# A change to a kernel

A Trainium2 kernel in raw Bass. Each change is traced through the code before it is run; then its result is given, and at the end why.

## The inputs

From the reference program:

~~~python
D_MODEL = 1024
BATCH = 1
SEQ = 256
DEPTH = 1
CHUNK = 64
D_SSM = D_MODEL // 2
SSM_GROUP = 16
N_GROUPS = D_SSM // SSM_GROUP
STATE = 64
N_HEADS = 8
HEAD_DIM = 64
D_ATTN = N_HEADS * HEAD_DIM
D_IN = D_SSM + 3 * D_ATTN
D_FF = 4 * D_MODEL
Q_BLOCK = 128
EPS = 1e-6
DT_MIN = 1e-3
DT_MAX = 1e-1
DEPTH_2 = 2
MLA_HEADS = 8
MLA_NOPE = 64
MLA_ROPE = 32
MLA_V = 64
MLA_Q_RANK = 256
MLA_KV_RANK = 128
NSA_HEADS = 8
NSA_KV_HEADS = 2
NSA_HPG = NSA_HEADS // NSA_KV_HEADS
NSA_HD = 64
NSA_ROT = NSA_HD // 4
L_CMP = 32
S_CMP = 16
CMP_HIDDEN = 128
L_SLC = 64
N_SEL = 16
WINDOW = 512
ROPE_THETA = 500000.0
D_FF_2 = 2816
ALPHA = (2 * DEPTH_2) ** 0.25
BETA = (8 * DEPTH_2) ** -0.25
LN_EPS = 1e-5
RMS_EPS = 1e-6
NEG = -1e30
BIG = 1e30
SPLITS = (MLA_Q_RANK, MLA_KV_RANK, MLA_ROPE, NSA_HEADS * NSA_HD, 6 * NSA_KV_HEADS * NSA_HD, 3 * NSA_HEADS, D_MODEL, D_MODEL)
D_IN_2 = sum(SPLITS)
_drawn_inputs = setup_inputs
def setup_inputs(seed=0):
    out = dict(first_inputs(seed))
    for name, value in second_inputs(seed + 1).items():
        if name != "x":
            out[name + "_2"] = value
    return out
def setup_inputs(seed=0):
    import zlib
    import numpy as np
    out = dict(_drawn_inputs(seed))
    spreads = {}
    factors = {'norm_mix': 5.144,
     'A_re': 64.0,
     'A_im': 3.159,
     'log_dt': 3.368,
     'B_re': 4.492,
     'B_im': 4.495,
     'C_re': 4.512,
     'C_im': 4.514,
     'b_glu': 8.0,
     'b_gate': 8.0,
     'norm_mlp': 3.25,
     'norm_final': 2.691,
     'q_norm_g_2': 8.0,
     'kv_norm_g_2': 8.0,
     'cmp_pe_k_2': 8.0,
     'cmp_k_w1_2': 3.432,
     'cmp_k_b1_2': 37.444,
     'cmp_k_w2_2': 3.366,
     'cmp_pe_v_2': 6.732,
     'cmp_v_b1_2': 8.0}
    for name, (base, spread) in spreads.items():
        noise = np.random.default_rng([zlib.crc32(name.encode()), seed]).standard_normal(out[name].shape)
        drawn = base * np.exp(spread * noise) if base else spread * noise
        out[name] = __import__('jax').numpy.asarray(drawn.astype(out[name].dtype))
    for name, factor in factors.items():
        out[name] = (out[name] * factor).astype(out[name].dtype)
    return out
~~~

## The kernel

This version passes the check below. Parts that the changes do not touch are left out, as marked.

~~~python
from contextlib import ExitStack
import numpy as np
import concourse.bass as bass
from concourse import mybir
F32 = mybir.dt.float32
F32R = mybir.dt.float32r
BF16 = mybir.dt.bfloat16
ALU = mybir.AluOpType
ACT = mybir.ActivationFunctionType
AX = mybir.AxisListType
P = 128
T = 256
NTT = T // P
D = 1024
KD = D // P
# ... lines 16 to 19 left out
STATES = 64
NG = 32
ST = NG * STATES // P
# ... lines 23 to 25 left out
SLAB = 2048
WCOLS = SLAB // KD
# ... lines 28 to 53 left out
for _name, _rows in (("norm_mix", 8), ("norm_mlp", 8), ("norm_final", 8), ("D_skip", 4), ("b_glu", 4),
# ... lines 55 to 57 left out
ROWS1 = _n
# ... lines 59 to 61 left out
                     ("ln_f2_b", 8), ("q_norm_g", 2), ("kv_norm_g", 1), ("cmp_k_b1", 1), ("cmp_v_b1", 1),
                     ("cmp_pe_k", 16), ("cmp_pe_v", 16)):
    ROW2[_name] = _n
    _n += _rows
# ... lines 66 to 72 stand in the diff
        ang = np.arange(T, dtype=np.float32)[:, None] * inv[None, :].astype(np.float32)
        cos, sin = np.cos(ang).astype(np.float32), np.sin(ang).astype(np.float32)
        c, s = np.ones((rows, T), np.float32), np.zeros((rows, T), np.float32)
        perm = np.zeros((rows, rows), np.float32)
        half = rot // 2
# ... lines 78 to 91 left out
def plan():
    slabs, used, last = [], [0, 0, 0, 0], [1, 2]
    def oldest():
        return 3 - sum(last)
    def add(what, part, slot=None):
# ... lines 97 to 162 left out
def hybrid_ssm_attention_kernel(nc, a, out):
    slabs, where = plan()
    for n, (_, _, slot, _u) in enumerate(slabs):
# ... lines 166 to 168 left out
    loads_so_far, total = [], [0, 0, 0, 0]
    for what, part, slot, _u in slabs:
        total[slot] += num_loads(what, part)
        loads_so_far.append(total[slot])
    with ExitStack() as ctx:
        def sb(name, shape, dt=F32):
            return ctx.enter_context(nc.sbuf_tensor(name, shape, dt))
        def sem(name):
            return ctx.enter_context(nc.semaphore(name))
        banks = ctx.enter_context(nc.psum_tensor("bank", [P, 8, 512], F32))
        bank = [banks[:, i, :] for i in range(8)]
        raw = sb("raw", [P, 4, SLAB])
        wh = sb("wh", [P, 4, SLAB], F32R)
        wl = sb("wl", [P, 4, SLAB], F32R)
        res = sb("res", [P, KD, T])
        tmp = sb("tmp", [P, KD, T])
        sq = sb("sq", [P, KD, T])
        u_parts = sb("u_parts", [P, KD, 2, T], F32R)
        uh, ul = u_parts[:, :, 0, :], u_parts[:, :, 1, :]
# ... lines 188 to 203 left out
        vec1 = sb("vec1", [P, ROWS1])
        vec2 = sb("vec2", [P, LAYERS, ROWS2])
        cmp_w2 = sb("cmp_w2", [P, LAYERS, 2, 2, HD])
        ident = sb("ident", [P, P])
        identb = sb("identb", [P, P], BF16)
        causal = sb("causal", [P, P], BF16)
        earlier = sb("earlier", [P, P], BF16)
# ... lines 211 to 226 left out
        raw_full = [sem(f"raw_full{i}") for i in range(4)]
        rounded = [sem(f"rounded{i}") for i in range(4)]
        split = [sem(f"split{i}") for i in range(4)]
        used = [sem(f"used{i}") for i in range(4)]
        dve_chain, act_chain, pool_chain = sem("dve_chain"), sem("act_chain"), sem("pool_chain")
        dve_n, act_n, pool_n = [0], [0], [0]
# ... lines 233 to 238 left out
        tr_ready = sem("tr_ready")
# ... lines 240 to 245 left out
        norm_out = sem("norm_out")
        norm_v = sem("norm_v")
        small_h, small_out = sem("small_h"), sem("small_out")
        tok_half = sem("tok_half")
        tok_stats = sem("tok_stats")
        tok_root = sem("tok_root")
        tok_scale = sem("tok_scale")
# ... lines 253 to 258 stand in the diff
        bank_zero = sem("bank_zero")
        seeded = sem("seeded")
        ffn_act = sem("ffn_act")
        gate_half, gate_sum = sem("gate_half"), sem("gate_sum")
# ... lines 263 to 270 left out
        def chain(eng, count, s, ins):
            count[0] += 1
            ins.then_inc(s, 1)
            eng.wait_ge(s, count[0])
        def slab_view(buf, slot, kt, c):
            return buf[:, slot, 0:kt * c].rearrange("p (k c) -> p k c", c=c)
# ... lines 277 to 280 left out
        def slab_loads(what, part, slot):
            def one(w_cols, kt, c):
                return [(slab_view(raw, slot, kt, c), w_cols)]
# ... lines 284 to 336 left out
        def sp_slab(sp, n, part=None, more=0):
            what, p0, slot, u = slabs[n]
            part = p0 if part is None else part
            if not (isinstance(more, int) and u + more == 0):
                sp.wait_ge(split[slot], more + u)
            for dst, src in slab_loads(what, part, slot):
                sp.dma_start(dst, src).then_inc(raw_full[slot], 16)
# ... lines 344 to 366 left out
        def act_round(act, n, more=0):
            what, part, slot, u = slabs[n]
            act.wait_ge(raw_full[slot], more * 16 + 16 * loads_so_far[n])
            if not (isinstance(more, int) and u + more == 0):
                act.wait_ge(used[slot], more + u)
            for src, dst in zip(slab_pieces(raw, n, False), slab_pieces(wh, n, True)):
                ins = act.copy(dst, src)
            ins.then_inc(rounded[slot], 1)
        def dve_split(dve, n, more=0):
            what, part, slot, u = slabs[n]
            dve.wait_ge(rounded[slot], more + u + 1)
            for src, upper, dst in zip(slab_pieces(raw, n, False), slab_pieces(wh, n, True), slab_pieces(wl, n, True)):
                ins = dve.tensor_tensor(dst, src, upper.bitcast(F32), ALU.subtract)
            ins.then_inc(split[slot], 1)
        def act_round_half(act, n, j):
            _w, _p, slot, u = slabs[n]
            if j == 0:
                act.wait_ge(raw_full[slot], 16 * loads_so_far[n])
                act.wait_ge(used[slot], u)
            c = slice(j * SLAB // 2, (j + 1) * SLAB // 2)
            ins = act.copy(wh[:, slot, c], raw[:, slot, c])
            if j == 1:
                ins.then_inc(rounded[slot], 1)
        def dve_split_quarter(dve, n, j):
            _w, _p, slot, u = slabs[n]
            if j == 0:
                dve.wait_ge(rounded[slot], u + 1)
# ... lines 394 to 396 left out
            if j == 3:
                ins.then_inc(split[slot], 1)
        def pe_slab(pe, n, more=0):
            slot, u = slabs[n][2:]
            pe.wait_ge(split[slot], more + u + 1)
            return slot
        def mm3(pe, o, wa, wb, xa, xb, start, stop, swap=False):
            for n, (w, x) in enumerate(((wa, xa), (wa, xb), (wb, xa))):
                if swap:
                    w, x = x, w
                mm = pe.matmul(o, w, x, start=start and n == 0, stop=stop and n == 2, skip_group_check=True)
            return mm
        zeros_t = zero_w[:, :].rearrange("p (a c) -> p a c", a=1).to_broadcast([P, T // P, P])
        def zero_bank(pe, b):
            for c in range(2):
                mm = pe.matmul(bank[b][:, c * T:(c + 1) * T], zero_w[:, :], zeros_t, start=c == 0, stop=True,
                               skip_group_check=True)
# ... lines 414 to 420 left out
        def rows_pe(pe, slot, b0, xh, xl, k0, j):
# ... lines 422 to 425 left out
            mm.then_inc(used[slot], 1)
        def rows_two(pe, b0, j, wait_a, wait_b):
# ... lines 428 to 435 left out
            mm.then_inc(used[slot_a], 1)
# ... lines 437 to 439 left out
            rows_part(pe, slot_b, b0, *b, 1, 1).then_inc(used[slot_b], 1)
        def ffn_pe(pe, n0, iters, has_up, ih0, j):
            per = 3 if has_up else 2
            net = net_index(j)
            def up_half(n, more, b, by_tile=False, turn=None):
# ... lines 445 to 460 left out
                mm.then_inc(used[slot], 1)
# ... lines 462 to 553 left out
        def seed(act, j, b0, scale, tt):
            if b0 == 4:
                act.wait_ge(bank_zero, (j - 1) // 3 + 1)
            else:
                act.wait_ge(norm_out, parts_count(j - 1, 1, 1))
# ... lines 559 to 563 left out
        def ffn_act_engine(act, n0, iters, has_up, ih0, j, scale):
            net = net_index(j)
            def epilogue(what, n, i, more, between=None):
# ... lines 567 to 569 left out
                if what == "up" and isinstance(i, int) and i == iters - 1:
                    act.wait_ge(tile_done, net + 1)
                    act.copy(up_z[:, 0, :], bank[6][:, T:2 * T]).then_inc(tile_half, 1)
                    act.wait_ge(used[slot], more + u + 1)
                    act.copy(up_z[:, 1, :], bank[7][:, T:2 * T]).then_inc(up_half_out, 1)
                    return
                if not has_up and isinstance(i, int) and i == iters - 1:
                    act.wait_ge(hid_ready, i + ih0)
                    act.wait_ge(tile_done, net + 1)
                    act.copy(gate_z[:, 0, :], bank[4][:, T:2 * T]).then_inc(tile_half, 1)
                    between()
                    act.wait_ge(used[slot], more + u + 1)
                    act.copy(gate_z[:, 1, :], bank[5][:, T:2 * T]).then_inc(gate_half, 1)
                    return
                act.wait_ge(used[slot], more + u + 1)
                if what == "up":
                    act.copy(up_z, halves(6)[1]).then_inc(up_half_out, 1)
# ... lines 587 to 590 left out
                act.copy(gate_z, halves(b)[1]).then_inc(gate_half, 1)
# ... lines 592 to 598 left out
            def round_product(b):
                act.wait_ge(hid_turned, net + 1)
                act.copy(hh[:, :, :], two(bank[b])).then_inc(hid_step, 1)
# ... lines 602 to 623 left out
        def ffn_dve_engine(dve, n0, iters, has_up, ih0, j):
            net = net_index(j)
            def epilogue(what, n, i, more, between=None):
# ... lines 627 to 668 left out
                if has_up and isinstance(i, int) and i == iters - 1:
# ... lines 670 to 683 left out
                    dve.tensor_tensor(lastl[:, 1, :], hid[:, 1, :], lasth[:, 1, :].bitcast(F32), ALU.subtract).then_inc(hid_ready, 1)
# ... lines 685 to 691 left out
                else:
                    if what == "down":
                        slot, u = slabs[n][2:]
                        dve.wait_ge(used[slot], more + u + 1)
# ... lines 696 to 703 left out
                dve.tensor_tensor(xl, hid[:, :, :], xh.bitcast(F32), ALU.subtract).then_inc(hid_ready, 1)
            def lower_product(b):
                dve.wait_ge(hid_step, 2 * ih0 + 2)
                dve.tensor_tensor(hl[:, :, :], two(bank[b]), hh[:, :, :].bitcast(F32), ALU.subtract).then_inc(hid_ready, 1)
# ... lines 708 to 730 left out
        y_tok = sq[:, :, :].rearrange("p k t -> p (k t)").rearrange("p (a d) -> p a d", a=NTT)
        gain_t, bias_t = (tmp[:, :, :].rearrange("p k t -> p (k t)")[:, i * D:(i + 1) * D] for i in range(2))
        def feats(x, half):
            return x[:, half * 512:(half + 1) * 512].rearrange("p (a c) -> p a c", a=2)
# ... lines 735 to 746 stand in the diff
        for l in range(LAYERS):
            LAST_SLAB += [where[("fa", l)] + 3 * SLABS2 - 1, where[("out2", l)] + 3, where[("fb", l)] + 3 * SLABS2 - 1]
        def out_count(j, tt, half):
# ... lines 750 to 752 left out
        def turn_half(pe, j, tt):
            y = y_tok if j == 1 else res_tok
            for half in range(2):
                pe.wait_ge(tok_out, out_count(j, tt, half))
                for k in range(4 * half, 4 * half + 4):
                    mm = pe.matmul(bank[2 * tt + half][:, (k % 4) * P:(k % 4 + 1) * P], y[:, tt, k * P:(k + 1) * P],
                                   ident[:, :], is_transpose=True, start=k % 4 == 0, stop=True, skip_group_check=True)
                mm.then_inc(turned, 1)
        def big_act(act, j, next_round, eps):
            def round_half(tt):
                c = slice(tt * P, (tt + 1) * P)
                for half in range(2):
                    act.wait_ge(turned, 2 + out_count(j, tt, half))
                    act.copy(uh[:, 4 * half:4 * half + 4, c],
                             bank[2 * tt + half].rearrange("p (k t) -> p k t", k=4)).then_inc(norm_h, 1)
            act.activation(affine[:, 0, 1:2], quarter[:, 1:2], ACT.Sqrt)
            for tt in range(NTT):
# ... lines 770 to 774 left out
                if j == 1:
                    for half in range(2):
                        act.wait_ge(tok_out, out_count(j, tt, half))
                        act.copy(res_tok[:, tt, half * 512:(half + 1) * 512], z_sums(j, tt, half)).then_inc(res_copy_act, 1)
# ... lines 779 to 796 left out
        def big_out(dve, j, rms, tt):
# ... lines 798 to 800 left out
            for half in range(2):
# ... lines 802 to 808 left out
                if rms:
                    ins = dve.scalar_tensor_tensor(out=(y_tok if j == 1 else res_tok)[:, tt, c], in0=z_sums(j, tt, half),
                                                   scalar=affine[:, tt, 0:1], in1=gain_t[:, c], op0=ALU.mult, op1=ALU.mult)
                else:
                    ins = dve.scalar_tensor_tensor(out=res_tok[:, tt, c], in0=y_tok[:, tt, c], scalar=affine[:, tt, 0:1],
                                                   in1=bias_t[:, c], op0=ALU.mult, op1=ALU.add)
                ins.then_inc(tok_out, 1)
        def big_lower(dve, j, tt):
            c = slice(tt * P, (tt + 1) * P)
            for half in range(2):
                k = slice(4 * half, 4 * half + 4)
                dve.wait_ge(norm_h, out_count(j, tt, half))
                dve.tensor_tensor(ul[:, k, c], bank[2 * tt + half].rearrange("p (k t) -> p k t", k=4),
                                  uh[:, k, c].bitcast(F32), ALU.subtract).then_inc(norm_out, 1)
        def big_dve(dve, j, rms, next_split):
# ... lines 824 to 828 left out
                if tt == 0:
                    half_stats(dve, j, 1, 0)
                big_lower(dve, j, tt)
            dve_split(dve, next_split)
# ... lines 833 to 841 stand in the diff
                src = a[g] if j == 2 else a[g][0]
                sp.dma_start(gain_t, src.rearrange("(o d) -> o d", o=1).to_broadcast([P, D])).then_inc(gain_in, 16)
                return
# ... lines 845 to 854 left out
        def keep_clock(pe, n, b):
            for _ in range(n):
                pe.matmul(bank[b][:, 0:T], zero_w[:, :], zeros_t, start=True, stop=True, skip_group_check=True)
# ... lines 858 to 863 left out
        def norm_act(act, idx, tb, kt, scale, y, o_h, meanwhile=None):
# ... lines 865 to 868 left out
            for k in range(kt):
                act.wait_ge(scaled, tb + k + 1)
                act.copy(o_h(k), y(k)).then_inc(small_h, 1)
        def norm_dve(dve, idx, tb, kt, gain, y, o_h, o_l):
            dve.wait_ge(root_done, idx + 1)
            chain(dve, dve_n, dve_chain, dve.reciprocal(rstd[:, :], rstd[:, :]))
            for k in range(kt + 2):
# ... lines 876 to 878 left out
                if k >= 2:
                    dve.wait_ge(small_h, tb + k - 1)
                    dve.tensor_tensor(o_l(k - 2), y(k - 2), o_h(k - 2).bitcast(F32), ALU.subtract).then_inc(small_out, 1)
# ... lines 882 to 887 left out
        def v1(name):
            return lambda k: vec1[:, ROW1[name] + k:ROW1[name] + k + 1]
# ... lines 890 to 904 left out
        col = lambda i: cols1[:, i, :]
        (DT, ADT, TURNS, WHOLE, FRAC, DECAY, AFRAC, SIN1, COS1, ARE, AIM, INV, FRE, FIM, CT) = range(15)
# ... lines 907 to 927 left out
        def wait_used(eng, n):
            slot, c = used_by(n)
            eng.wait_ge(used[slot], c)
        def lin_pe(pe, n, b, ready=None, kt=KD, c=WCOLS, tiles=2, xa=tile_u, xb=tile_l, inc=True):
            slot = pe_slab(pe, n)
            order = [(f, k) for f in range(tiles) for k in range(kt)]
            if ready is not None:
                order.sort(key=lambda x: x[1])
            for f, k in order:
                if ready is not None and f == 0:
                    ready(k)
                mm = mm3(pe, bank[b + f // 2][:, (f % 2) * T:(f % 2 + 1) * T],
                         slab_view(wh, slot, kt, c)[:, k, f * P:(f + 1) * P],
                         slab_view(wl, slot, kt, c)[:, k, f * P:(f + 1) * P],
                         xa(k), xb(k), k == 0 and (f % 2 == 0 or ready is None), k == kt - 1)
            if inc:
                mm.then_inc(used[slot], 1)
            return mm
        def first_tokens(pe, n, b, j=None):
            slot = pe_slab(pe, n)
            w, v = slab_view(wh, slot, KD, WCOLS), slab_view(wl, slot, KD, WCOLS)
            for tt in range(NTT):
# ... lines 950 to 952 left out
                for k in range(KD):
                    if k % 4 == 0 and j is not None:
                        pe.wait_ge(norm_out, parts_count(j, tt, k // 4))
                    mm = mm3(pe, bank[b][:, tt * WCOLS:(tt + 1) * WCOLS], uh[:, k, c], ul[:, k, c], w[:, k, :], v[:, k, :],
                             k == 0, k == KD - 1)
            mm.then_inc(used[slot], 1)
        def pair_tokens(pe, n, b, j):
# ... lines 960 to 962 left out
            for tt in range(NTT):
                c = slice(tt * P, (tt + 1) * P)
                for k in range(KD):
                    if tt == 0 and k == 6:
                        turn_half(pe, j, 1)
                    if k % 4 == 0:
                        pe.wait_ge(norm_out, parts_count(j, tt, k // 4))
                    if tt + 1 < NTT or k + 1 < KD:
                        mm3(pe, two(bank[b + tt]), uh[:, k, c], ul[:, k, c], both(wh, k), both(wl, k), k == 0, k == KD - 1)
                for x, w in ((uh, wl), (ul, wh), (uh, wh)) if tt == NTT - 1 else ():
                    for i, s in enumerate((slot, LEAD)):
                        mm = pe.matmul(two(bank[b + tt])[:, i, :], x[:, KD - 1, c], w[:, s, (KD - 1) * WCOLS:KD * WCOLS],
                                       start=False, stop=True, skip_group_check=True)
                        if x is uh and w is wh:
                            mm.then_inc(used[s], 1)
        def lin_quarter(pe, n, b, j):
# ... lines 979 to 985 left out
            if j == 3:
                mm.then_inc(used[slot], 1)
# ... lines 988 to 1017 left out
        def b1_sp(sp):
            for tt in range(NTT):
                sp.dma_start(res_tok[:, tt, :], a["x"][0].rearrange("(a p) d -> p a d", p=P)[:, tt, :]).then_inc(x_in[tt], 16)
            for n in range(N_FFN1):
                if n == 1:
                    start_vectors(sp, list(ROW1)[5:])
                    sp.dma_start(small[0:ST, 0:2], a["log_dt"][0].rearrange("(s g) -> s g", g=2)).then_inc(vec_in, 16)
                if n == 3:
                    steps_and_c(sp)
                    b_load(sp, 0)
                if n == 4:
                    b_load(sp, 1)
                if n in (6, 7, 8):
# ... lines 1031 to 1036 stand in the diff
            sp.wait_ge(glu_l, 2)
            sp.wait_ge(av_done, HEADS)
            gain_loads(sp, BIG["mlp1"])
            sp.wait_ge(y_done, ST)
# ... lines 1041 to 1047 left out
        def pool_consts(pool):
            def link(ins):
                chain(pool, pool_n, pool_chain, ins)
            link(pool.memset(ident[:, :], 0.0))
            link(pool.affine_select(out=ident[:, :], in_=ident[:, :], compare_op=ALU.not_equal, fill=1.0, base=0,
                                    pattern=[[-1, P]], channel_multiplier=1))
            pool.tensor_copy(identb[:, :], ident[:, :]).then_inc(consts, 1)
# ... lines 1055 to 1073 left out
        def pool_cmp_consts(pool):
            def link(ins):
                chain(pool, pool_n, pool_chain, ins)
# ... lines 1077 to 1079 left out
                                        pattern=[[-1, KVH * N_CMP]], channel_multiplier=1))
            link(pool.memset(own_head[:, :, :], 1.0))
            link(pool.affine_select(out=own_head[:, :, :], in_=own_head[:, :, :], compare_op=ALU.is_ge, fill=0.0, base=0,
                                    pattern=[[-N_CMP, HPG], [-HPG * N_CMP, KVH]], channel_multiplier=1))
# ... lines 1084 to 1089 stand in the diff
                                          pattern=[[0, 2], [1, P]], channel_multiplier=-1)
            for h in range(HEADS):
                pool.wait_ge(ln_done, h + 1)
# ... lines 1093 to 1109 left out
        def b1_pe_start(pe):
            pe.wait_ge(vec_in, N_VEC)
            pe.transpose(bank[0][:, 0:ROWS1], rows_in[0:ROWS1, 0:P], ident[0:ROWS1, 0:ROWS1])
            pe.wait_ge(prep_dve, 1)
            pe.transpose(bank[0][:, 3 * P:3 * P + ST], rows_in[0:ST, 3 * P:4 * P], ident[0:ST, 0:ST]).then_inc(tr_ready, 1)
        def b1_pe_vec2(pe):
            pe.wait_ge(vec2_in, N_VEC2)
            for l in range(LAYERS):
                mm = pe.transpose(bank[7][:, P * l:P * l + ROWS2], rows_later[0:ROWS2, P * l:P * (l + 1)],
                                  ident[0:ROWS2, 0:ROWS2])
            mm.then_inc(vec2_t, 1)
        def b1_dve_start(dve):
            link = lambda ins: chain(dve, dve_n, dve_chain, ins)
# ... lines 1123 to 1133 left out
            for n, tt in enumerate((1, 0)):
# ... lines 1135 to 1137 left out
                dve.tensor_scalar(y_tok[:, tt, 512:], res_tok[:, tt, 512:], affine[:, tt, 0:1], None,
                                  ALU.mult).then_inc((y_dve, y_first)[n], (START_DVE, 1)[n])
            dve.wait_ge(vec_in, N_VEC)
# ... lines 1141 to 1151 stand in the diff
            lre, lim = vec1[:, ROW1["A_re"]:ROW1["A_re"] + ST], vec1[:, ROW1["A_im"]:ROW1["A_im"] + ST]
            link(dve.tensor_scalar(half_b[:, :], vec1[:, ROW1["b_gate"]:ROW1["b_gate"] + 2 * KD], 0.5, None, ALU.mult))
            dve.wait_ge(prep_act, 1)
            TT(col(ADT), lre, col(DT), ALU.mult)
            link(dve.scalar_tensor_tensor(out=col(TURNS), in0=lim, scalar=1.0 / (2 * PI), in1=col(DT), op0=ALU.mult, op1=ALU.mult))
            link(dve.tensor_scalar(col(WHOLE), col(TURNS), ROUND, ROUND, ALU.add, ALU.subtract))
            dve.tensor_tensor(col(FRAC), col(TURNS), col(WHOLE), ALU.subtract).then_inc(prep_dve, 1)
        def b1_dve_factors(dve):
            link = lambda ins: chain(dve, dve_n, dve_chain, ins)
            TT = lambda o, x, y, op: link(dve.tensor_tensor(o, x, y, op))
            lre, lim = vec1[:, ROW1["A_re"]:ROW1["A_re"] + ST], vec1[:, ROW1["A_im"]:ROW1["A_im"] + ST]
            dve.wait_ge(prep_act, 2)
            TT(col(ARE), col(DECAY), col(COS1), ALU.mult)
            link(dve.tensor_scalar(col(ARE), col(ARE), 1.0, None, ALU.subtract))
            TT(col(AIM), col(DECAY), col(SIN1), ALU.mult)
            TT(col(INV), lre, lre, ALU.mult)
            TT(col(CT), lim, lim, ALU.mult)
            TT(col(INV), col(INV), col(CT), ALU.add)
            link(dve.reciprocal(col(INV), col(INV)))
            TT(col(FRE), col(ARE), lre, ALU.mult)
            TT(col(CT), col(AIM), lim, ALU.mult)
            TT(col(FRE), col(FRE), col(CT), ALU.add)
            TT(col(FRE), col(FRE), col(INV), ALU.mult)
            TT(col(FIM), col(AIM), lre, ALU.mult)
            TT(col(CT), col(ARE), lim, ALU.mult)
# ... lines 1177 to 1233 left out
        def dve_phase(dve, i):
# ... lines 1235 to 1237 left out
            dve.tensor_tensor(s, s, c, ALU.subtract).then_inc(ph_ready, 1)
# ... lines 1239 to 1244 left out
        def pe_bu(pe, *tiles):
# ... lines 1246 to 1252 left out
            for part in range(2):
                for s in tiles:
                    i, j = s // 4, s % 4
                    r = slice(32 * j, 32 * j + 32)
                    mm = pe.matmul(bank[s % 2][:, part * T:(part + 1) * T], b_t[part][r, i, :], us[r, i, :], start=True, stop=True,
                                   skip_group_check=True)
# ... lines 1259 to 1300 left out
        def pe_z(pe, h):
# ... lines 1302 to 1310 left out
            pe.matmul(bank[b][:, T:T + P], kT[r, j, P:T], qT[r, j, P:T], start=False, stop=True,
                      skip_group_check=True).then_inc(z_done, 1)
        def pe_tri(pe, h):
# ... lines 1314 to 1318 left out
            for c in (0, T):
                mm = pe.matmul(bank[b][:, c:c + P], identb[:, :], earlier[:, :], start=False, stop=True,
                               skip_group_check=True)
            mm.then_inc(tri_done, 1)
        def pe_av(pe, h):
# ... lines 1324 to 1331 left out
            pe.matmul(bank[6][r, 0:T], v_tok[:, 0, c], at_w[:, 0:T], start=True, stop=True, skip_group_check=True)
            pe.matmul(bank[6][r, P:T], v_tok[:, 1, c], at_w[:, T:T + P], start=False, stop=True,
                      skip_group_check=True).then_inc(av_done, 1)
        def act_softplus(act, h):
            link = lambda ins: chain(act, act_n, act_chain, ins)
# ... lines 1337 to 1349 left out
        def act_o(act, j):
            act.wait_ge(av_done, 2 * j + 2)
            act.copy(bh[:, KS + j, :], bank[6][:, 0:T]).then_inc(o_half, 1)
        def dve_o(dve, j):
            dve.wait_ge(o_half, j + 1)
            dve.tensor_tensor(bl[:, KS + j, :], bank[6][:, 0:T], bh[:, KS + j, :].bitcast(F32), ALU.subtract).then_inc(o_taken, 1)
# ... lines 1356 to 1368 stand in the diff
                    w, v = slab_view(wh, slot, KD, WCOLS)[:, k, :], slab_view(wl, slot, KD, WCOLS)[:, k, :]
                    if g in (6, 7):
                        mm = mm3(pe, o, uh[:, k, c], ul[:, k, c], w, v, f + k == 0, k == KD - 1)
                    else:
                        mm = mm3(pe, o, w[:, c], v[:, c], uh[:, k, :], ul[:, k, :], f + k == 0, k == KD - 1)
            if half != 0:
                mm.then_inc(used[slot], 1)
        def b1_pe(pe):
            pe.wait_ge(consts, 9)
            keep_clock(pe, KC0, 5)
            for g in range(2):
                if g == 0:
                    pe.wait_ge(y_act, START_ACT[0] + START_ACT[1])
                    pe.wait_ge(y_dve, START_DVE)
                    pe.wait_ge(y_first, 1)
                else:
# ... lines 1385 to 1393 stand in the diff
            pe_slab1(pe, 1)
            pe_slab1(pe, 2)
            pe_slab1(pe, 3)
# ... lines 1397 to 1456 left out
            pe.wait_ge(bu_free, ST)
            lin_pe(pe, N_UP1, 0, None, KS, 512, 4, *upper(KS))
            pe.wait_ge(w_exp, HEADS)
            lin_pe(pe, N_GLU, 2, lambda k: pe.wait_ge(gelu_l, k // 2 + 1), KS, DS, 4, *upper(0))
# ... lines 1461 to 1466 left out
            lin_pe(pe, N_UP1 + 3, 2, lambda k: pe.wait_ge(glu_l, k // 2 + 1), KS, 512, 4, *upper(0))
# ... lines 1468 to 1471 left out
        def pe_up_first(pe, n, half):
# ... lines 1473 to 1479 left out
            if half == 1:
                mm.then_inc(used[slot], 1)
# ... lines 1482 to 1501 left out
        def act_up(act, n0, r, q):
            p = q // 2
            if q % 2:
                for f in range(2):
                    k = 4 * p + 2 * f
                    act.wait_ge(merged_sum, 4 * r + 2 * p + f + 1)
                    act.copy(uh[:, k:k + 2, :], merged[:, k:k + 2, :]).then_inc(merged_h, 1)
# ... lines 1509 to 1515 left out
        def dve_merge(dve, r, p, read):
# ... lines 1517 to 1520 left out
            for f, k in enumerate(two_tiles):
                dve.wait_ge(merged_h, 4 * r + 2 * p + f + 1)
                dve.tensor_tensor(ul[:, k, :], merged[:, k, :], uh[:, k, :].bitcast(F32), ALU.subtract).then_inc(merged_l, 1)
# ... lines 1524 to 1528 left out
        def act_evict(act, g):
            wait_used(act, N_IN1 + g)
            b = bank[4 + g % 2]
            if g < 2:
                act.copy(us[:, 2 * g:2 * g + 2, :], two(b)).then_inc(lin_free[g % 2], 1)
# ... lines 1534 to 1542 left out
        def b1_act(act):
            link = lambda ins: chain(act, act_n, act_chain, ins)
# ... lines 1545 to 1548 left out
            link(act.activation(y_tok[:, 1, :], res_tok[:, 1, :], ACT.Square, scale=D ** -0.5, accum_out=moments[:, 1, 1:2]))
# ... lines 1550 to 1552 left out
            for n, tt in enumerate((1, 0)):
                act.wait_ge(tok_scale, n + 1)
                act.activation(y_tok[:, tt, 0:512], res_tok[:, tt, 0:512], ACT.Identity,
                               scale=affine[:, tt, 0:1]).then_inc(y_act, START_ACT[n])
            act.wait_ge(raw_full[0], 16)
            for half in range(2):
                c = slice(half * SLAB // 2, (half + 1) * SLAB // 2)
                act.copy(wh[:, 0, c], raw[:, 0, c]).then_inc((first_half, rounded[0])[half], 1)
# ... lines 1561 to 1571 stand in the diff
            act_evict(act, 0)
            act_round(act, 3)
            act.wait_ge(prep_dve, 3)
            act.activation(col(DECAY), col(ADT), ACT.Exp)
            link(act.activation(col(AFRAC), col(FRAC), ACT.Abs))
            act.activation(col(SIN1), col(FRAC), ACT.Sin, scale=2 * PI)
            act.activation(col(COS1), col(AFRAC), ACT.Sin, scale=-2 * PI, bias=quarter[:, 0:1]).then_inc(prep_act, 1)
# ... lines 1579 to 1638 left out
            for i in range(2):
                link(act.activation(us[:, 2 * i:2 * i + 2, :], us[:, 2 * i:2 * i + 2, :], ACT.Gelu_apprx_tanh))
                act.copy(bh[:, 2 * i:2 * i + 2, :], us[:, 2 * i:2 * i + 2, :]).then_inc(gelu_h, 1)
# ... lines 1642 to 1644 left out
            for f in range(KS):
                ins = act.activation(gated[:, f, :], bank[2 + f // 2][:, (f % 2) * T:(f % 2 + 1) * T], ACT.Sigmoid,
                                     bias=v1("b_glu")(f))
                if f % 2:
                    ins.then_inc(glu_sig, 1)
            for i in range(2):
                act.wait_ge(glu_y, i + 1)
                act.copy(bh[:, 2 * i:2 * i + 2, :], us[:, 2 * i:2 * i + 2, :]).then_inc(glu_h, 1)
# ... lines 1653 to 1661 left out
            big_act(act, 1, N_OUT1 + 5, 2)
            ffn_act_engine(act, N_FFN1, SLABS1, False, 0, 2, 0.5)
            big_act(act, 2, N_FFN1 + 2 * SLABS1 + 2, 1)
# ... lines 1665 to 1675 stand in the diff
            b1_dve_factors(dve)
            b1_dve_inputs(dve)
            dve_split(dve, 4)
# ... lines 1679 to 1721 left out
            for i in range(2):
                dve.wait_ge(gelu_h, i + 1)
                dve.tensor_tensor(bl[:, 2 * i:2 * i + 2, :], us[:, 2 * i:2 * i + 2, :], bh[:, 2 * i:2 * i + 2, :].bitcast(F32),
                                  ALU.subtract).then_inc(gelu_l, 1)
# ... lines 1726 to 1734 left out
            for i in range(2):
                dve.wait_ge(glu_h, i + 1)
                dve.tensor_tensor(bl[:, 2 * i:2 * i + 2, :], us[:, 2 * i:2 * i + 2, :], bh[:, 2 * i:2 * i + 2, :].bitcast(F32),
                                  ALU.subtract).then_inc(glu_l, 1)
# ... lines 1739 to 1819 left out
        def b2_sp(sp, l):
            if l == 0:
                sp.wait_ge(y_done, ST)
                sp.dma_start(tables[:, 0:4 * T + 2 * P], a["shape_tables"][:, 0:4 * T + 2 * P]).then_inc(rope_in, 16)
            b2_ffn_sp(sp, l, "fa")
            for n in range(where[("in2", l)] + 1, where[("fb", l)]):
                if n == where[("in2", l)] + 4:
                    sp.wait_ge(split[LEAD], slabs[where[("in2", l)]][3] + 1)
# ... lines 1828 to 1850 left out
        def pe_scores(pe, l, p):
# ... lines 1852 to 1854 left out
            for tt in range(NTT):
                c = unit_cols(tt)
                for e, (q_, k_, _v, _h, _w) in enumerate(pair):
                    pe.matmul(bank[e][:, c], q_(slice(tt * P, (tt + 1) * P)), k_(slice(0, (tt + 1) * P)), start=tt == 0, stop=True,
                              skip_group_check=True)
# ... lines 1860 to 1872 left out
        def pe_values(pe, l, p):
# ... lines 1874 to 1888 left out
            if w == 2:
                if p == HEADS // 2 + 1:
                    pe.wait_ge(ct_taken, l + 1)
                pe.matmul(bank[6][:, 0:T], v_blocks[:, pair[0][3], :], p_cmp_t, start=False, stop=True,
                          skip_group_check=True).then_inc(o_done, 2)
        def out_group(p):
            return p if p < HEADS // 2 else HEADS // 2 + (p - HEADS // 2) // 2
        def b2_pe(pe, l):
# ... lines 1897 to 1900 left out
            for i in range(6):
# ... lines 1902 to 1912 left out
                else:
# ... lines 1914 to 1921 left out
                    mm.then_inc(used[slot], 1)
# ... lines 1923 to 1946 left out
            mm.then_inc(used[slot], 1)
            pe_perm(pe, l, 3)
            pe.wait_ge(small_out, vt + 1)
            def cmp_hidden(i):
                pe.wait_ge(cmp_in[i], 16 * (l + 1))
                pe.wait_ge(x_sum, 2 * l + 2 - i)
                for k in range(16):
                    r = slice(32 * (k % 4), 32 * (k % 4) + 32)
                    mm = pe.matmul(cmp_sums(i)[r, :], x_f[i][:, k, :], cmp_w1[i][:, k, :], start=k < 4, stop=k >= 12,
                                   skip_group_check=True)
# ... lines 1957 to 1977 left out
            mm.then_inc(used[slot], 1)
# ... lines 1979 to 2049 left out
        def act_turned(act, l, p, e):
# ... lines 2051 to 2054 left out
            act.copy(probs_t[2 * (p % 2) + e], bank[2 + e][:, 0:ATT]).then_inc(t_taken, 1)
# ... lines 2056 to 2081 left out
        def b2_act(act, l):
# ... lines 2083 to 2089 left out
            act.copy(vsw, bank[5].rearrange("p (a w d) -> p a w d", a=NTT, w=2)).then_inc(v_read, 1)
            for i in range(6):
# ... lines 2092 to 2104 left out
                if i == 0:
                    act.copy(cq, two(b)).then_inc(norm_in, 2)
                    idx, tb = norms[("q", l)]
                    norm_squares(act, tb, 2, lambda k: cq[:, k, :])
                elif i == 1:
                    act.copy(ckv, b[:, 0:T]).then_inc(norm_in, 1)
                    act.activation(gn_f, b[32:56, T:2 * T], ACT.Tanh, scale=0.5).then_inc(gn_in, 1)
                    act.copy(kpe, b[0:ROPE_M, T:2 * T])
                    act.copy(kpe_rot, b[HD:QK_M, T:2 * T]).then_inc(lin2[1], 1)
# ... lines 2114 to 2121 left out
                elif i == 4:
                    act.copy(rope_raw[r % 2][:, 0, :], b[:, 0:T])
                    act.copy(vc, b[:, T:2 * T]).then_inc(lin2[0], 2)
                else:
                    act.copy(rope_raw[r % 2], two(b)).then_inc(lin2[1], 1)
# ... lines 2127 to 2134 left out
            act.copy(ctok[1], cmp_sums(1)).then_inc(ctok_in, 1)
            act.wait_ge(tok_done, l + 1)
            for tt in range(NTT):
                act.copy(vm[:, tt, :], bank[4 + tt][:, :]).then_inc(lin2[tt], 1)
            act.wait_ge(cmp_done, 2 * l + 2)
            act.copy(ctok[0], cmp_sums(0)).then_inc(ctok_in, 1)
# ... lines 2141 to 2149 left out
            for b in range(2):
                for e in range(2):
                    act.copy(km[0:HD, 4 * b + e:4 * b + e + 3:2, :], two(bank[b])[e * HD:(e + 1) * HD]).then_inc(km_k, 1)
# ... lines 2153 to 2157 left out
            for s in range(NP + 2):
# ... lines 2159 to 2168 left out
                if s >= 2 and group_ends(s - 2):
                    act.wait_ge(o_done, NU * l + 2 * (s - 1))
                    act.copy(bh[:, out_group(s - 2), :], bank[6][:, 0:T]).then_inc(o2_half, 1)
# ... lines 2172 to 2222 left out
        def b2_dve(dve, l):
# ... lines 2224 to 2289 left out
            dve.tensor_tensor(s3, s3, bc3(c_sums[:, 0, :]), ALU.subtract).then_inc(cs_shift, 1)
# ... lines 2291 to 2299 left out
            for s in range(NP + 2):
# ... lines 2301 to 2311 left out
                if s >= 2 and group_ends(s - 2):
                    dve.wait_ge(o2_half, 8 * l + out_group(s - 2) + 1)
                    dve.tensor_tensor(bl[:, out_group(s - 2), :], bank[6][:, 0:T], bh[:, out_group(s - 2), :].bitcast(F32),
                                      ALU.subtract).then_inc(o2_taken, 1)
# ... lines 2316 to 2404 left out
~~~

## The check

Each version is built for the chip and then run in the instruction-level simulator with its race detector on. The run must end, and the outputs must be finite and agree with the reference within bounds. A version can fail by a data race, a semaphore race, a deadlock, NaN or inf, wrong values, a read of memory that it has not written, or a refusal by the build. The simulator fills memory that was never written with NaN and refuses most reads of bytes that still belong to an earlier tile.

## Change 1, to the kernel above

~~~diff
--- before.py
+++ after.py
@@ -66,7 +66,7 @@
 ROWS2 = _n
 SLABS1 = FF1 // (2 * P)
 SLABS2 = FF2 // (2 * P)
-KC0, KC1, KC2 = 15, 8, 10
+KC0, KC1, KC2 = 15, 8, 5
 def shape_tables():
     def rope(rot, rows, at):
         inv = 1.0 / (np.float32(THETA) ** (np.arange(0, rot, 2, dtype=np.float32) / np.float32(rot)))
@@ -253,6 +253,7 @@
         tok_out = sem("tok_out")
         y_act, y_dve = sem("y_act"), sem("y_dve")
         turned = sem("turned")
+        first_split, next_half, next_split = sem("first_split"), sem("next_half"), sem("next_split")
         first_half, y_first = sem("first_half"), sem("y_first")
         gain_in = sem("gain_in")
         res_copy_act = sem("res_copy_act")
@@ -735,12 +736,7 @@
         def z_sums(j, tt, half):
             return bank[Z_BANK[j] + 2 * tt + half]
         def turned_tile(k):
-            b = START_BANKS[k // 4]
-            return banks[:, b:b + 2, (k % 4) * P:(k % 4 + 1) * P]
-        def scaled_tile(k):
-            return tmp[:, k % 4, :]
-        def by_half(tile):
-            return tile.rearrange("p (a t) -> p a t", a=NTT)
+            return bank[START_BANKS[k // 4] + k % 2][:, k // 2 % 2 * T:(k // 2 % 2 + 1) * T]
         Z_BANK = {j: 4 if j in (1, 4, 7) else 0 for j in range(1, 9)}
         START_BANKS = (6, 2)
         LAST_SLAB = [None, where["out1"] + 3, where["ffn1"] + 2 * SLABS1 - 1]
@@ -833,9 +829,9 @@
         def start_parts(dve):
             for k in range(KD):
                 dve.wait_ge(norm_v, k + 1)
-                v = scaled_tile(k)
-                chain(dve, dve_n, dve_chain, dve.tensor_copy(uh[:, k, :], v))
-                dve.tensor_tensor(ul[:, k, :], v, uh[:, k, :].bitcast(F32), ALU.subtract).then_inc(norm_out, 1)
+                dve.scalar_tensor_tensor(out=ul[:, k, :], in0=turned_tile(k), scalar=v1("norm_mix")(k),
+                                         in1=uh[:, k, :].bitcast(F32), op0=ALU.mult,
+                                         op1=ALU.subtract).then_inc(norm_out, 1)
         def gain_loads(sp, j):
             g, b = {1: ("norm_mlp", None), 2: ("norm_final", None)}.get(j, ({3: "ln_f1", 4: "ln_mix", 5: "ln_f2"}[3 + j % 3],) * 2)
             if b is None:
@@ -1031,6 +1027,8 @@
                     later_vectors(sp, n - 6)
                 if n == 12:
                     cmp_weights(sp)
+                if slabs[n][2:] == (0, 1):
+                    sp.wait_ge(first_split, 1)
                 sp_slab(sp, n)
             n0 = N_FFN1
             sp_slab(sp, n0)
@@ -1084,6 +1082,9 @@
             pool.affine_select(out=own_head[:, :, :], in_=own_head[:, :, :], compare_op=ALU.is_ge, fill=0.0, base=N_CMP - 1,
                                pattern=[[N_CMP, HPG], [HPG * N_CMP, KVH]], channel_multiplier=-1).then_inc(cmp_consts, 1)
         def b1_pool(pool):
+            pool.wait_ge(rounded[0], 1)
+            c = slice(SLAB // 2, SLAB)
+            pool.tensor_tensor(wl[:, 0, c], raw[:, 0, c], wh[:, 0, c].bitcast(F32), ALU.subtract).then_inc(split[0], 1)
             def keep_earlier_keys(t):
                 v = t.rearrange("p (a b) -> p a b", b=P)[:, 0:3:2, :]
                 return pool.affine_select(out=v, in_=v, compare_op=ALU.is_gt, fill=0.0, base=0,
@@ -1141,11 +1142,14 @@
             dve.tensor_copy(rows_in[0:ST, 3 * P:4 * P].rearrange("p (g s) -> p g s", g=2),
                             small[0:ST, 0:2].rearrange("p (g o) -> p g o", o=1).to_broadcast([ST, 2, STATES])).then_inc(prep_dve, 1)
             dve.wait_ge(first_half, 1)
-            c = slice(0, SLAB // 2)
-            dve.tensor_tensor(wl[:, 0, c], raw[:, 0, c], wh[:, 0, c].bitcast(F32), ALU.subtract)
-            dve.wait_ge(tr_ready, 1)
-            link(dve.tensor_copy(vec1[:, :], bank[0][:, 0:ROWS1]))
-            dve.tensor_copy(col(CT), bank[0][:, 3 * P:3 * P + ST]).then_inc(prep_dve, 1)
+            for q in range(2):
+                c = slice(q * SLAB // 4, (q + 1) * SLAB // 4)
+                ins = dve.tensor_tensor(wl[:, 0, c], raw[:, 0, c], wh[:, 0, c].bitcast(F32), ALU.subtract)
+                if q == 0:
+                    dve.wait_ge(tr_ready, 1)
+                    link(dve.tensor_copy(vec1[:, :], bank[0][:, 0:ROWS1]))
+                    dve.tensor_copy(col(CT), bank[0][:, 3 * P:3 * P + ST]).then_inc(prep_dve, 1)
+            ins.then_inc(first_split, 1)
         def b1_dve_params(dve):
             link = lambda ins: chain(dve, dve_n, dve_chain, ins)
             TT = lambda o, x, y, op: link(dve.tensor_tensor(o, x, y, op))
@@ -1356,13 +1360,24 @@
         def pe_slab1(pe, g, half=None):
             n, b = N_IN1 + g, 4 + g % 2
             slot = slabs[n][2]
+            if g < 2:
+                for k in range(KD):
+                    if g == 0:
+                        pe.wait_ge(norm_out, k + 1)
+                    if k == 0:
+                        pe.wait_ge((first_split, next_split)[g], 1)
+                    if k == KD // 2:
+                        pe_slab(pe, n)
+                    for f in range(2):
+                        c = slice(f * P, (f + 1) * P)
+                        mm = mm3(pe, bank[b][:, f * T:(f + 1) * T], slab_view(wh, slot, KD, WCOLS)[:, k, c],
+                                 slab_view(wl, slot, KD, WCOLS)[:, k, c], uh[:, k, :], ul[:, k, :], f + k == 0, k == KD - 1)
+                mm.then_inc(used[slot], 1)
+                return
             if half != 1:
                 pe_slab(pe, n)
                 if g >= 2:
                     pe.wait_ge(lin_free[g % 2], g // 2)
-            if g == 0:
-                lin_pe(pe, n, b, lambda k: pe.wait_ge(norm_out, k + 1))
-                return
             for f in (0, 1) if half is None else (half,):
                 o, c = bank[b][:, f * T:(f + 1) * T], slice(f * P, (f + 1) * P)
                 for k in range(KD):
@@ -1385,9 +1400,8 @@
                     b1_pe_start(pe)
                 for tt in range(NTT):
                     for k in range(4 * g, 4 * g + 4):
-                        mm = pe.matmul(bank[START_BANKS[g] + tt][:, (k % 4) * P:(k % 4 + 1) * P],
-                                       y_tok[:, tt, k * P:(k + 1) * P], ident[:, :], is_transpose=True, start=k % 4 == 0,
-                                       stop=True, skip_group_check=True)
+                        mm = pe.matmul(turned_tile(k)[:, tt * P:(tt + 1) * P], y_tok[:, tt, k * P:(k + 1) * P], ident[:, :],
+                                       is_transpose=True, start=tt == 0 and k % 4 < 2, stop=True, skip_group_check=True)
                 mm.then_inc(turned, 1)
             keep_clock(pe, KC2, 5)
             pe_slab1(pe, 0)
@@ -1561,11 +1575,15 @@
             act.wait_ge(prep_dve, 2)
             for k in range(KD):
                 act.wait_ge(turned, k // 4 + 1)
-                if k >= 4:
-                    act.wait_ge(norm_out, k - 3)
-                act.activation(by_half(scaled_tile(k)), turned_tile(k), ACT.Identity,
+                if k >= 2:
+                    act.wait_ge(norm_out, k - 1)
+                act.activation(uh[:, k, :], turned_tile(k), ACT.Identity,
                                scale=v1("norm_mix")(k)).then_inc(norm_v, 1)
-            act_round(act, 1)
+            slot = slabs[1][2]
+            act.wait_ge(raw_full[slot], 16 * loads_so_far[1])
+            for half in range(2):
+                c = slice(half * SLAB // 2, (half + 1) * SLAB // 2)
+                act.copy(wh[:, slot, c], raw[:, slot, c]).then_inc((next_half, rounded[slot])[half], 1)
             act.wait_ge(prep_dve, 2)
             act.activation(col(DT), col(CT), ACT.Exp).then_inc(prep_act, 1)
             act_round(act, 2)
@@ -1665,11 +1683,13 @@
         def b1_dve(dve):
             link = lambda ins: chain(dve, dve_n, dve_chain, ins)
             b1_dve_start(dve)
-            dve.wait_ge(rounded[0], 1)
-            c = slice(SLAB // 2, SLAB)
-            dve.tensor_tensor(wl[:, 0, c], raw[:, 0, c], wh[:, 0, c].bitcast(F32), ALU.subtract).then_inc(split[0], 1)
             start_parts(dve)
-            dve_split(dve, 1)
+            slot = slabs[1][2]
+            for half in range(2):
+                dve.wait_ge((next_half, rounded[slot])[half], 1)
+                c = slice(half * SLAB // 2, (half + 1) * SLAB // 2)
+                dve.tensor_tensor(wl[:, slot, c], raw[:, slot, c], wh[:, slot, c].bitcast(F32),
+                                  ALU.subtract).then_inc((next_split, split[slot])[half], 1)
             b1_dve_params(dve)
             dve_split(dve, 2)
             dve_split(dve, 3)
~~~

### Trace

1. Hunks in order.
 - `KC2` 10 to 5: dummy matmuls on bank 5.
 - Three semaphores: `first_split`, `next_half`, `next_split`.
 - `turned_tile` moves to one bank per tile; `scaled_tile` and `by_half` go.
 - `start_parts`: DVE computes `ul` from PSUM and `uh`.
 - `b1_sp`: a wait on `first_split` before slot 0's second load.
 - `b1_pool`: second half of `wl[:, 0]`, incrementing `split[0]`.
 - `b1_dve_start`: first half in two quarters around the `vec1` copy.
 - `pe_slab1`: own branch for g < 2.
 - Start transposes: new layout and start flags.
 - `b1_act`: writes `uh` directly; rounds slab 1 in halves.
 - `b1_dve`: drops the slot 0 second half; splits slab 1 in halves.

2. Layout. With `START_BANKS = (6, 2)`: k=0 is bank 6 columns 0-255, k=1 bank 7 0-255, k=2 bank 6 256-511, k=3 bank 7 256-511. For k=4 and 6 it is bank 2, for k=5 and 7 bank 3. Each `[:, tt * P:(tt + 1) * P]` is one 128-column piece, and all pieces are disjoint.

3. Do the start flags destroy a tile? In g=0 at tt=0 the order is k=0 (start, bank 6), k=1 (start, bank 7), k=2 and k=3 (no start). At tt=1 there is no start. The Trainium skill's PSUM page says a start clears bits for the whole bank on the written quadrants, and a matmul without it overwrites where the bit is clear. Both starts come first in their bank and each column is written once afterwards, so every piece overwrites. These are fp32 transposes, so the 2-byte slot behaviour does not apply.

4. Can ACT and DVE meet in one bank? Both now read `turned_tile`. ACT at k >= 2 waits `norm_out >= k - 1`, meaning DVE has finished tiles 0 to k-2. DVE can only be on k-1 then.
 - k=1: ACT on bank 7, DVE on tile 0 in bank 6.
 - k=2: ACT on bank 6, DVE on tile 1 in bank 7.
 - k=4: ACT on bank 2, DVE on tile 3 in bank 7.
 - k=7: ACT on bank 3, DVE on tile 6 in bank 2.
 Neighbouring tiles never share a bank. Meanwhile PE writes bank 0 (`b1_pe_start`), 2 and 3 (before `turned` 2), 5 and 4. ACT waits `turned >= 2` before k=4. PE's later work follows `norm_out >= 8` in `pe_slab1(pe, 0)`, so DVE's last read of bank 3 is over.

5. Values. ACT writes `uh = gain * x` rounded to F32R, incrementing `norm_v`; DVE waits `norm_v >= k + 1` and computes `x * gain - uh`. It is the same upper and lower split as before without the staging tile. The instruction has one PSUM tensor input, one SBUF tensor input and a [P,1] scalar, which fits the engine rules. `vec1` is written under `link`, whose wait completes it before `prep_dve` reaches 2, and ACT waits `prep_dve` 2. The data reaches DVE from PE through `turned`, then `norm_v`.

6. Slot 0 split. `slab_view` places tile k at columns 256k, so `SLAB // 2` = 1024 covers k=0..3. PE waits `first_split` at k=0 and `split[0] >= 1` at k=4. DVE waited `first_half`; Pool waits `rounded[0] >= 1`. Thus both halves of `wh` and `wl` are complete before use. `first_split` sits on the second quarter; could the first still be unfinished? Both are DVE instructions on its FIFO queue, and the `link` wait on the `vec1` copy lies between them, a later DVE instruction that has completed by then.

7. Reuse of slot 0. SP would overwrite `raw[:, 0]` while DVE still reads its half, since `split[0]` now means only Pool. The line `if slabs[n][2:] == (0, 1): sp.wait_ge(first_split, 1)` covers that; `sp_slab` adds `split[0] >= 1` for Pool. The comparison needs each slab entry to be a tuple; the append in `plan` is left out. Unpacking works either way, so that line remains unproved.

8. Is `split[0]` ambiguous now that Pool and DVE both raise it? DVE's next increment needs `rounded[0] >= 2`, which needs the second load, which SP issues only after `split[0] >= 1`; ACT also needs `used[0] >= 1` from PE, past its own wait. The two increments are ordered, as are Pool's wait on `rounded[0]` and the second rounding.

9. Can the new waits form a cycle? Pool needs ACT's second copy, which follows `tok_scale` and `raw_full[0]`, neither shown to need PE. `first_split` needs `tr_ready`, which needs `vec_in` and `prep_dve` 1. SP issues its shown `vec_in` loads at n=1. Previously `split[0]` came after `b1_dve_start`, so SP already depended on the same `tr_ready`. Pool's new operation stands at the head of `b1_pool`, and `ln_done` waits come later. No cycle appears.

10. Slab 1. `last` begins `[1, 2]` and `oldest` returns 3 minus its sum, so the first slots differ; slab 1 is a first use (the old `act_round(act, 1)` had no `used` wait in that case). ACT raises `next_half`, then `rounded[slot]`; DVE raises `next_split`, then `split[slot]`. PE takes `next_split` at k=0, `pe_slab` at k=4. The reload's `split` wait follows the second half on DVE, whose first half is earlier in the FIFO. Totals for `rounded` and `split` remain one per slab.

11. `pe_slab1` for g=0 and 1: the start is at `f + k == 0`, so f=1's first matmul lands on cleared bits in bank 4 or 5 and overwrites. `used[slot]` is raised once each, as before. `keep_clock` on bank 5 is on the same engine and is cleared by g=1's start.

12. Names and operands. `big_dve` has a parameter `next_split`, which shadows the semaphore inside it only. Pool's `tensor_tensor` reads and writes SBUF only, which GpSimd may do; the skill does not say anything against an F32R output there. The removed helpers have no printed use left.

13. Weighing: the riskiest new access is SP's reload of `raw[:, 0]` against DVE's quarters, closed by the `first_split` wait given tuple entries. The shared PSUM reads are closed by `act.wait_ge(norm_out, k - 1)` with alternating banks. No fault was followed to failure, so a pass is expected.

Verdict before the run: it passes the check (chance of passing: 83 in 100).

### Result

The version passed the check. It also gave the right result on a Trainium2 chip.

## Why change 1 passed

A near version failed with a data race:

~~~text
PsumBankConflict: PSUM bank conflict (core 0): DVE READ(bank) and the earlier Activation READ(bank) both use PSUM bank 6, partitions 0-31, and nothing orders them: the earlier instruction is Activation instruction #17 and engine DVE is only synchronized with Activation instructions through #14.
Prior Instruction I-668 : ACT Activation wait:S[turned]>=1 out=[dt.float32r@u_parts_set+1536:[[4096, 128], [1, 256]]] in=[dt.float32@bank_set+3456:[[4096, 128], [512, 2], [1, 128]], 0, dt.float32@vec1_set+3:[[80, 128], [1, 1]], 0] func=ActivationFunctionType.Identity  update:S[norm_v]++1
[cut]
~~~

From that version to this one:

~~~diff
--- before.py
+++ after.py
@@ -737,8 +737,5 @@
             return bank[Z_BANK[j] + 2 * tt + half]
         def turned_tile(k):
-            b = START_BANKS[k // 4]
-            return banks[:, b:b + 2, (k % 4) * P:(k % 4 + 1) * P]
-        def by_half(tile):
-            return tile.rearrange("p (a t) -> p a t", a=NTT)
+            return bank[START_BANKS[k // 4] + k % 2][:, k // 2 % 2 * T:(k // 2 % 2 + 1) * T]
         Z_BANK = {j: 4 if j in (1, 4, 7) else 0 for j in range(1, 9)}
         START_BANKS = (6, 2)
@@ -833,6 +830,6 @@
             for k in range(KD):
                 dve.wait_ge(norm_v, k + 1)
-                dve.scalar_tensor_tensor(out=by_half(ul[:, k, :]), in0=turned_tile(k), scalar=v1("norm_mix")(k),
-                                         in1=by_half(uh[:, k, :].bitcast(F32)), op0=ALU.mult,
+                dve.scalar_tensor_tensor(out=ul[:, k, :], in0=turned_tile(k), scalar=v1("norm_mix")(k),
+                                         in1=uh[:, k, :].bitcast(F32), op0=ALU.mult,
                                          op1=ALU.subtract).then_inc(norm_out, 1)
         def gain_loads(sp, j):
@@ -1404,7 +1401,6 @@
                 for tt in range(NTT):
                     for k in range(4 * g, 4 * g + 4):
-                        mm = pe.matmul(bank[START_BANKS[g] + tt][:, (k % 4) * P:(k % 4 + 1) * P],
-                                       y_tok[:, tt, k * P:(k + 1) * P], ident[:, :], is_transpose=True, start=k % 4 == 0,
-                                       stop=True, skip_group_check=True)
+                        mm = pe.matmul(turned_tile(k)[:, tt * P:(tt + 1) * P], y_tok[:, tt, k * P:(k + 1) * P], ident[:, :],
+                                       is_transpose=True, start=tt == 0 and k % 4 < 2, stop=True, skip_group_check=True)
                 mm.then_inc(turned, 1)
             keep_clock(pe, KC2, 5)
@@ -1580,5 +1576,7 @@
             for k in range(KD):
                 act.wait_ge(turned, k // 4 + 1)
-                act.activation(by_half(uh[:, k, :]), turned_tile(k), ACT.Identity,
+                if k >= 2:
+                    act.wait_ge(norm_out, k - 1)
+                act.activation(uh[:, k, :], turned_tile(k), ACT.Identity,
                                scale=v1("norm_mix")(k)).then_inc(norm_v, 1)
             slot = slabs[1][2]
~~~

The weakest place is the pair of PSUM reads. DVE now reads `in0=turned_tile(k)`, the tile that ACT also reads, so both engines sit on the start banks at once. Two lines together keep them apart: `bank[START_BANKS[k // 4] + k % 2]` puts each tile in one bank, neighbours in different banks, and `act.wait_ge(norm_out, k - 1)` lets ACT start tile k only when DVE has finished tile k-2, so ACT is at most one tile ahead of the tile DVE is on.

The near version had neither. Its tile was `banks[:, b:b + 2, ...]`, so every one of the first four tiles lay in banks 6 and 7, and ACT had no `norm_out` wait. The message fits: output offset 1536 is tile 3 (512 per tile), and input offset 3456 is bank 6, column 384, with a step of 512 over two banks. DVE was ordered only through #14, three before #17, so its unnamed read is likely tile 0.

The rule is the PSUM page's and the message's: two engines may not use one bank and quadrant at once, two reads included. Here the wait bars ACT's tile 3 in bank 7 until DVE has finished tile 1, the previous tile in that bank.

The trace in hindsight. The forecast was right. Step 4 decided it, and its bank pairs recount correctly: tiles 1, 2, 4 and 7 on ACT use banks 7, 6, 2 and 3, against 6, 7, 7 and 2 on DVE. Step 7 left open whether the entries of `slabs` are tuples; the clean race check makes it likely that the comparison holds and the `first_split` wait is issued, since a list would never equal `(0, 1)`. Step 10 took slab 1 as a first use from the left-out body of `plan`, partly a guess; the pass supports it. Step 9's freedom from a cycle also leaned on left-out `vec_in` loads, and the run ended.

To carry over. When a change makes a second engine read a PSUM tile directly, list the bank of each tile and how many tiles one engine may run ahead, since two reads of one bank by different engines conflict as well. Spreading every tile over the same two banks takes away the alternation that a one-tile lead needs.
